# A change to a kernel

A Trainium2 kernel in Tile. Each change is traced through the code before it is run; then its result is given, and at the end why.

## The inputs

From the reference program:

~~~python
D_MODEL = 1024
BATCH = 1
SEQ = 128
DEPTH = 2
DEC_BATCH = 1
DEC_SEQ = 512
PAST_LEN = 256
GRID_W = 64
N_MIXERS = 2
N_HYENA_LAYERS = (DEPTH + 1) // 2
N_ATTN_LAYERS = DEPTH // 2
N_HEADS = 8
N_KV_HEADS = 2
HEAD_DIM = 128
QKV_DIM = (N_HEADS + 2 * N_KV_HEADS) * HEAD_DIM
Q_BLOCK = 128
ROPE_THETA = 10000.0
QK_EPS = 1e-6
HYENA_ORDER = 2
POS_EMB_DIM = 33
FILTER_WIDTH = 64
N_INNER_MLPS = 2
FAST_DECAY_PCT = 0.3
SLOW_DECAY_PCT = 1.5
DECAY_TARGET = 1e-2
MOD_SHIFT = 0.0
D_FF = 2816
LN_EPS = 1e-5
N_MOD = 6
DN_ALPHA = (2 * DEPTH) ** 0.25
DN_BETA = (8 * DEPTH) ** -0.25
kernel_name = 'hybrid_hyena_gqa_diffusion_step'
F32 = jnp.float32
~~~

The reference program's inputs, by name, type and shape:

~~~text
x_prompt: float32 [1, 128, 1024]
x_sample: float32 [1, 512, 1024]
cache_k: float32 [1, 1, 256, 2, 128]
cache_v: float32 [1, 1, 256, 2, 128]
c: float32 [1, 1024]
c_ctx: float32 [1024]
w_mod: float32 [2, 1024, 6144]
b_mod: float32 [2, 6144]
ln_g: float32 [2, 2, 1024]
ln_b: float32 [2, 2, 1024]
hy_in_w: float32 [1, 1024, 3072]
hy_in_b: float32 [1, 3072]
hy_short_w: float32 [1, 3, 3072]
hy_short_b: float32 [1, 3072]
hy_pos_w1: float32 [1, 33, 64]
hy_pos_b1: float32 [1, 64]
hy_pos_w2: float32 [1, 2, 64, 64]
hy_pos_b2: float32 [1, 2, 64]
hy_pos_wout: float32 [1, 64, 2048]
hy_freq: float32 [1, 64]
hy_filt_bias: float32 [1, 1024]
hy_out_w: float32 [1, 1024, 1024]
hy_out_b: float32 [1, 1024]
at_qkv_w: float32 [1, 1024, 1536]
at_qkv_b: float32 [1, 1536]
at_q_gain: float32 [1, 128]
at_k_gain: float32 [1, 128]
at_o_w: float32 [1, 1024, 1024]
at_o_b: float32 [1, 1024]
ff_in_w: float32 [2, 1024, 5632]
ff_in_b: float32 [2, 5632]
ff_conv_w: float32 [2, 3, 5632]
ff_conv_b: float32 [2, 5632]
ff_out_w: float32 [2, 2816, 1024]
ff_out_b: float32 [2, 1024]
~~~

## The kernel

This version passes the check below. Parts that the changes do not touch are left out, as marked.

~~~python
import math
from contextlib import ExitStack
import numpy as np
import concourse.bacc as bacc
import concourse.bass as bass
import concourse.tile as tile
from concourse import bass_utils, mybir
from concourse.masks import make_identity
F32 = mybir.dt.float32
F32R = mybir.dt.float32r
AF = mybir.ActivationFunctionType
ALU = mybir.AluOpType
AX = mybir.AxisListType
P = 128
D = 1024
KD = D // P
L = 512
LC = 128
NT = L + LC
FF = 2816
KF = FF // P
WC = 644
WO = 642
C0 = 514
ALPHA = 4.0 ** 0.25
# ... lines 26 to 33 left out
LAT3 = (0, 1, 2)
REST = (3, 4)
ALL5 = (0, 1, 2, 3, 4)
def shape_constants():
    f4 = np.float32
    def pos(n):
# ... lines 40 to 44 left out
        lo, hi = math.log(1e-2) / 1.5, math.log(1e-2) / 0.3
# ... lines 46 to 71 left out
    cols = np.tile(np.arange(64), L // 64).astype(f4)
# ... lines 73 to 81 left out
def laid_out(x):
    def col(a):
        return a.reshape(-1, P).T
    def dup(a):
        return np.concatenate([a, a]).reshape(P, 1)
    parts = [("c", col(x["c"])), ("cc", col(x["c_ctx"])), ("bm0", col(x["b_mod"][0])), ("bm1", col(x["b_mod"][1])),
# ... lines 88 to 95 stand in the diff
    for k, a in parts:
        COLS[k] = (n, n + a.shape[1])
        n += a.shape[1]
    out = {"cols": np.concatenate([a for _, a in parts], 1)}
    fm = np.zeros((P, 4, P), np.float32)
    w1, w2 = x["hy_pos_w1"][0], x["hy_pos_w2"][0]
    for r in range(2):
        fm[64 * r:64 * r + 33, 0, 64 * r:64 * r + 64] = w1
        fm[64 * r:64 * r + 64, 1, 64 * r:64 * r + 64] = w2[0]
        fm[64 * r:64 * r + 64, 2 + r, :] = np.concatenate([w2[1], w2[1]], 1)
# ... lines 106 to 111 stand in the diff
    out["xr"] = xt
    out["w_mod"] = x["w_mod"]
    out["hy_in"] = x["hy_in_w"][0].reshape(KD, P, 12, 256).transpose(2, 1, 0, 3)
    out["ff_in"] = x["ff_in_w"].reshape(2, KD, P, KF, 256).transpose(0, 3, 2, 1, 4)
    out["hy_out"] = x["hy_out_w"][0].reshape(KD, P, D).transpose(1, 0, 2)
    out["at_o"] = x["at_o_w"][0].reshape(KD, P, D).transpose(1, 0, 2)
    out["ff_out"] = x["ff_out_w"].reshape(2, KF, P, 2, 512).transpose(0, 3, 2, 1, 4)
    out["qkv"] = x["at_qkv_w"][0].reshape(KD, P, 3, 512).transpose(2, 1, 0, 3)
    out["qkv_b"] = x["at_qkv_b"]
    g = [x["at_k_gain"][0], x["at_q_gain"][0]]
    out["gains"] = np.concatenate([np.stack([a, a.reshape(64, 2)[:, ::-1].reshape(P)]) for a in g]).reshape(1, 4 * P)
    out["ck"] = x["cache_k"][0, 0].transpose(2, 1, 0)
    out["cv"] = x["cache_v"][0, 0].reshape(2, P, 256).transpose(1, 0, 2)
# ... lines 125 to 130 stand in the diff
        self.n = 0
        self.cst = self.pool(ctx, "cst")
        self.wp = self.pool(ctx, "wp")
        self.sp = self.pool(ctx, "sp")
        self.open_psum()
        self.dram = ctx.enter_context(tc.tile_pool(name="dram", bufs=1, space=bass.MemoryType.DRAM))
    def uid(self, s):
        self.n += 1
        return f"{s}_{self.n}"
    def pool(self, stack, name, side=None, bufs=1, space=None):
        kw = {"space": space} if space else {}
        return stack.enter_context(self.tc.tile_pool(name=name, bufs=bufs, side=side, reuse_waits="tile", **kw))
    def open_psum(self):
        self.psum_stack = ExitStack()
        self.p1 = self.pool(self.psum_stack, "p1", bufs=8, space=bass.MemoryType.PSUM)
    def ps1(self):
        return self.p1.tile([P, 512], F32, tag="p1", name=self.uid("p1"))
    def raw(self, shape):
        return self.wp.tile(shape, F32, tag="raw", name=self.uid("raw"), bufs=3)
# ... lines 150 to 156 stand in the diff
        self.nc.scalar.copy(out=hi, in_=full)
        (lo_eng or self.nc.vector).tensor_tensor(out=lo, in0=full, in1=hi.bitcast(F32), op=ALU.subtract)
    def mm3(self, out, sh, sl, mh, ml, start, stop):
        mm = self.nc.tensor.matmul
        mm(out, lhsT=sh, rhs=mh, start=start, stop=False)
        mm(out, lhsT=sh, rhs=ml, start=False, stop=False)
        mm(out, lhsT=sl, rhs=mh, start=False, stop=stop)
    def vec(self, name):
        a, b = COLS[name]
        return self.cols[:, a:b]
    def setup(self):
        nc, io, cst = self.nc, self.io, self.cst
        self.cols = cst.tile([P, io["cols"].shape[1]], F32, name="cols")
# ... lines 170 to 189 left out
    def ln_g(self, l, j):
        return self.vec("ln_g")[:, (2 * l + j) * 8:(2 * l + j + 1) * 8]
    def ln_b(self, l, j):
        return self.vec("ln_b")[:, (2 * l + j) * 8:(2 * l + j + 1) * 8]
# ... lines 194 to 197 left out
    def mods_units(self, l, rounds):
        nc = self.nc
        for r in rounds:
            ps = None
            for k in range(KD):
                if ps is None:
                    ps = self.ps1()
                raw = self.raw([P, 2048])
                nc.sync.dma_start(out=raw, in_=self.io["w_mod"][l, k * P:(k + 1) * P, r * 2048:(r + 1) * 2048])
                for j in range(4):
                    nc.tensor.matmul(ps[32 * j:32 * j + 32, :], lhsT=self.condT[:, k, :],
                                     rhs=raw[:, j * 512:(j + 1) * 512], start=(k == 0), stop=(k == KD - 1),
                                     skip_group_check=True, tile_position=(0, 32 * j))
                if k == KD - 1:
                    sb = self.small([P, 512])
                    nc.scalar.copy(out=sb, in_=ps)
                    pt = self.ps1()
                    for q in range(4):
                        nc.tensor.transpose(out=pt[:, q * P:(q + 1) * P], in_=sb[:, q * P:(q + 1) * P], identity=self.ident)
                    v = pt.rearrange("p (q j i) -> p i j q", q=4, i=32)
                    for i in range(2):
                        nc.vector.tensor_tensor(
                            out=self.modsT[l][:, i, r * 16:(r + 1) * 16].rearrange("p (j q) -> p j q", q=4),
                            in0=v[:, i], in1=self.vec(f"bm{l}")[:, r * 16:(r + 1) * 16].rearrange("p (j q) -> p j q", q=4),
                            op=ALU.add)
                yield
    def to_dram_rows(self, vecs, n, name):
        nc = self.nc
        ps = self.ps1()
# ... lines 227 to 232 left out
    def derive(self, l):
        nc = self.nc
        v = self.cst.tile([P, 9, 8], F32, tag="derv", name=f"derv{l}", bufs=1)
        tmp = self.cst.tile([P, 8], F32, tag="dtmp", name=f"dtmp{l}", bufs=1)
        for i in range(2):
            nc.vector.tensor_copy(out=v[:, i, :], in_=self.mod(l, i, 2))
            nc.vector.tensor_copy(out=v[:, 2 + i, :], in_=self.mod(l, i, 5))
        nc.vector.tensor_scalar_mul(v[:, 4, :], self.ln_g(l, 0), ALPHA)
        for i in range(2):
            nc.vector.tensor_tensor(out=tmp, in0=self.mod(l, i, 5), in1=self.out_b(l, 1), op=ALU.mult)
            nc.vector.scalar_tensor_tensor(out=v[:, 5 + i, :], in0=self.ln_b(l, 0), scalar=ALPHA, in1=tmp,
                                           op0=ALU.mult, op1=ALU.add)
            if l == 0:
                nc.vector.tensor_tensor(out=v[:, 7 + i, :], in0=self.mod(0, i, 2), in1=self.out_b(0, 0), op=ALU.mult)
        n = 9 if l == 0 else 7
        self.dv = getattr(self, "dv", {})
        self.dv[l] = self.to_dram_rows(v[:, 0:n, :], n, f"dv{l}")
    def derive_next(self):
# ... lines 251 to 258 left out
        self.dn = self.to_dram_rows(v, 3, "dn")
    def h_scalars(self, g, b, l, shift, scale, name):
        nc = self.nc
        a = self.cst.tile([P, 2, 8], F32, name=name + "a")
        s = self.cst.tile([P, 2, 8], F32, name=name + "b")
        for i in range(2):
            nc.vector.tensor_tensor(out=a[:, i], in0=self.mod(l, i, scale), in1=g, op=ALU.mult)
# ... lines 266 to 277 stand in the diff
            return h[0], h[1], slice(i * P, (i + 1) * P)
        return h[2], h[3], slice((i - 3) * P, (i - 2) * P)
    def make_h(self, x, i, h, a, b):
        nc = self.nc
        hh, hl, cs = self.h_part(h, i)
# ... lines 283 to 296 left out
    def rstd(self, var, out, n, eps_col):
# ... lines 298 to 301 left out
        nc.scalar.activation(sd, ve, AF.Sqrt)
        nc.vector.reciprocal(out=out, in_=sd)
        nc.vector.tensor_tensor(out=sd, in0=out, in1=out, op=ALU.mult)
        nc.vector.tensor_tensor(out=sd, in0=sd, in1=ve, op=ALU.mult)
        nc.vector.tensor_scalar(out=sd, in0=sd, scalar1=-0.5, scalar2=1.5, op0=ALU.mult, op1=ALU.add)
        nc.vector.tensor_tensor(out=out, in0=out, in1=sd, op=ALU.mult)
    def residual(self, ps, x, g, n):
        nc = self.nc
        t = self.small([P, 512])
        cs = slice(n * 512, (n + 1) * 512)
        nc.vector.tensor_tensor(out=t, in0=ps, in1=g[:, cs], op=ALU.mult)
        nc.gpsimd.tensor_tensor(out=x[:, cs], in0=x[:, cs], in1=t, op=ALU.add)
    def layer_norm(self, x):
        nc = self.nc
        st = self.tiny([P, 2, 6], "bnst")
        for n in range(2):
            nc.vector.bn_stats(out=st[:, n, :], in_=x[:, n * 512:(n + 1) * 512])
        mv = self.tiny([P, 2], "mv")
        nc.vector.bn_aggr(out=mv, in_=st)
# ... lines 321 to 325 left out
    def fm_load(self, w):
        raw = self.raw([P, KD, 256])
        self.nc.sync.dma_start(out=raw, in_=w)
        return raw
    def fm_weights(self, raw, half):
        wh = self.whl([P, KD, P])
        wl = self.whl([P, KD, P])
        self.split(raw[:, :, half * P:(half + 1) * P], wh, wl, self.nc.gpsimd)
        return wh, wl
    def fm_chunk(self, ws, hh, hl, n):
        ps = self.ps1()
        for k in range(KD):
            self.mm3(ps[:, :n], ws[0][:, k], ws[1][:, k], hh[:, k], hl[:, k], k == 0, k == KD - 1)
        return ps
    def fm_tile(self, raw, half, h):
        ws = self.fm_weights(raw, half)
        return self.fm_chunk(ws, h[0], h[1], 384), self.fm_chunk(ws, h[2], h[3], 256)
    def fm_tiles(self, parts, h, pending):
        ws, a = [], []
        for p in parts:
            ws.append(self.fm_weights(*p))
            a.append(self.fm_chunk(ws[-1], h[0], h[1], 384))
# ... lines 348 to 354 stand in the diff
        bias = vec[:, o:o + 1]
        for dst, src in ((zs[:, 1:385], ps[0][:, 0:384]), (zs[:, 385:513], ps[1][:, 0:128]), (zs[:, 515:643], ps[1][:, 128:256])):
# ... lines 357 to 432 stand in the diff
        a = self.small([P, n])
        for i, w in enumerate(parts):
            ps = self.ps1()
            nc.tensor.matmul(ps[:, 0:320], lhsT=w, rhs=rhs, start=True, stop=True)
            nc.vector.tensor_scalar(out=a[:, 320 * i:320 * i + 320], in0=ps[:, 0:320], scalar1=b, scalar2=freq,
                                    op0=ALU.add, op1=ALU.mult)
        t = self.small([P, n])
# ... lines 440 to 447 left out
    def filter_mlp(self, fp):
        nc, io = self.nc, self.io
# ... lines 450 to 463 left out
    def filter_consts(self, fp):
        nc, io = self.nc, self.io
# ... lines 466 to 473 left out
    def filter_weights(self, fp, g):
        nc, io = self.nc, self.io
        raw = fp.tile([P, 2, 256], F32, tag="wor", name=f"wor{g}", bufs=2)
# ... lines 477 to 488 left out
    def filter_group(self, fp, g, kst, ws):
        nc = self.nc
        sh, sl, dec, fb = ws
        th, tl, tctx = [], [], None
        for t in (4, 0, 1, 2, 3):
# ... lines 494 to 497 left out
            kt = fp.tile([P, 2, 256], F32, tag="kt", name=f"kt{g}_{t}", bufs=3)
# ... lines 499 to 513 left out
        kst[g] = d
        def piece(j):
            return fp.tile([P, 512], F32, tag="K", name=f"K{g}_{j}", bufs=3)
        for part in range(2):
# ... lines 518 to 533 left out
        for part in range(2):
# ... lines 535 to 538 left out
    def first_h(self, h):
        nc = self.nc
        a, b = self.modsT[0][:, :, 8:16], self.modsT[0][:, :, 0:8]
        for k0 in range(0, KD, 3):
            m = min(3, KD - k0)
            raw = self.raw([P, m, NT])
            nc.sync.dma_start(out=raw, in_=self.io["xt"][:, k0:k0 + m])
            for j in range(m):
                k = k0 + j
                full = self.small([P, NT])
                for i, cs in ((0, slice(0, L)), (1, slice(L, NT))):
                    nc.vector.tensor_scalar(out=full[:, cs], in0=raw[:, j, cs], scalar1=a[:, i, k:k + 1],
                                            scalar2=b[:, i, k:k + 1], op0=ALU.mult, op1=ALU.add)
                self.split(full[:, 0:384], h[0][:, k], h[1][:, k])
                self.split(full[:, 384:640], h[2][:, k], h[3][:, k], nc.gpsimd if k % 2 else None)
    def hyena(self, h, xy, fill, kst, hy):
        nc, io = self.nc, self.io
        cons = {}
        for nm, key in (("f", "k_fwd"), ("i", "k_inv")):
            ch = hy.tile([P, 2, 2, 256], F32R, name=f"dft{nm}h")
            cl = hy.tile([P, 2, 2, 256], F32R, name=f"dft{nm}l")
            for m in range(2):
                t = self.small([P, 2, 256])
                nc.sync.dma_start(out=t, in_=io[key][:, m])
                self.split(t, ch[:, m], cl[:, m])
# ... lines 564 to 573 left out
        def conv(part, g, half, ps=None):
# ... lines 575 to 577 left out
            return self.conv_tile(ps, self.vec("hv"), part * 8 + 2 * g + half, 24)
        class Group:
            pass
        def begin(g):
            q = Group()
            q.eo, q.uc = {}, {}
            q.K = hy.tile([P, 5, 512], F32, tag="K", name=f"Kr{g}")
# ... lines 585 to 591 stand in the diff
            nc.vector.tensor_tensor(out=uc, in0=t1[:, C0:WO], in1=tv[:, C0:WO], op=ALU.mult)
            eo = hy.tile([P, 2, 256], F32, tag="eo", name=self.uid("eo"), bufs=2)
            nc.vector.tensor_tensor(out=eo[:, 0], in0=u[:, 0], in1=u[:, 1], op=ALU.add)
# ... lines 595 to 614 left out
        def spectrum(g, q):
            eh, el, ec = q.e
            K = q.K
            zh = hy.tile([P, 4, 2, 256], F32R, tag="zh", name=self.uid("zh"))
            zl = hy.tile([P, 4, 2, 256], F32R, tag="zl", name=self.uid("zl"))
            def dft(out, m, b0):
                for f in range(2):
                    fs = slice(f * P, (f + 1) * P)
                    for t in range(2):
# ... lines 624 to 631 stand in the diff
                self.split(m1, zh[:, o].rearrange("p f c -> p (f c)"), zl[:, o].rearrange("p f c -> p (f c)"))
            pa = [self.ps1(), self.ps1()]
            dft(pa[0], 0, 0)
            dft(pa[1], 1, 2)
            product(0, 0, pa[0], 2, pa[1], ALU.add)
            product(3, 0, pa[1], 2, pa[0], ALU.subtract)
            pb = [self.ps1(), self.ps1()]
            dft(pb[0], 0, 2)
            dft(pb[1], 1, 0)
            product(2, 1, pb[0], 3, pb[1], ALU.add)
            product(1, 1, pb[1], 3, pb[0], ALU.subtract)
            pc = self.ps1()
# ... lines 644 to 651 stand in the diff
            nc.vector.tensor_tensor(out=m1[:, 1], in0=pc[:, 0:256], in1=ki, op=ALU.mult)
            nc.vector.tensor_tensor(out=m2[:, 1], in0=pc[:, 256:512], in1=kr, op=ALU.mult)
            nc.vector.tensor_tensor(out=yc[:, 0], in0=m1[:, 0], in1=m2[:, 0], op=ALU.add)
            nc.vector.tensor_tensor(out=yc[:, 1], in0=m1[:, 1], in1=m2[:, 1], op=ALU.subtract)
            return zh, zl, yc
        def inverse(g, z, x0s):
            zh, zl, yc = z
            for half in range(2):
                ct = 2 * g + half
                cs = slice(half * P, (half + 1) * P)
                ps, pc = self.ps1(), self.ps1()
                for dst, z0 in ((0, 0), (1, 2)):
                    out = ps[:, dst * 256:(dst + 1) * 256]
                    for m in range(2):
                        for f in range(2):
                            self.mm3(out, zh[:, z0 + m, f, cs], zl[:, z0 + m, f, cs], ih[:, m, f], il[:, m, f],
# ... lines 668 to 676 stand in the diff
                nc.vector.tensor_tensor(out=xy[:, ct, 0:512:2], in0=ye[:, 0], in1=x0[:, 0:512:2], op=ALU.mult)
                nc.vector.tensor_tensor(out=xy[:, ct, 511:0:-2], in0=ye[:, 1], in1=x0[:, 511:0:-2], op=ALU.mult)
                nc.vector.tensor_tensor(out=xy[:, ct, 512:640], in0=pc[:, 0:LC], in1=x0[:, C0:WO], op=ALU.mult)
        z, x0s = {}, {}
        for g in range(4):
            q = begin(g)
            if g == 0:
                first = self.fm_tiles([tile_of(1, 0, 0), tile_of(2, 0, 0), tile_of(1, 0, 1)], h, [])
            else:
                first = [None] * 3
            t1 = conv(1, g, 0, first[0])
            tv = conv(2, g, 0, first[1])
            gated(q, 0, t1, tv)
# ... lines 690 to 692 left out
            turn(q, 0)
            tv = conv(2, g, 1)
            gated(q, 1, t1, tv)
            x0s[g] = [conv(0, g, 0)]
            turn(q, 1)
            x0s[g].append(conv(0, g, 1))
            z[g] = spectrum(g, q)
        for _ in fill:
            pass
        return lambda: inverse(3, z[3], x0s[3])
    def ffn_in(self, l, h, hid, fill, pending):
        nc = self.nc
        w = self.io["ff_in"][l]
        for j in range(0, KF, 2):
            rg = self.fm_load(w[j // 2])
            rv = self.fm_load(w[11 + j // 2])
            parts = [(rg, 0), (rv, 0), (rg, 1), (rv, 1)]
            got = self.fm_tiles(parts[:3], h, pending) if j == 0 else []
            for half in range(2):
                o = j + half
# ... lines 713 to 722 stand in the diff
    def attention(self, h, hstack, ap, oT, outs, pending, after):
        nc, io, tc = self.nc, self.io, self.tc
        kTh = ap.tile([P, 2, 768], F32R, name="kTh")
# ... lines 726 to 731 left out
        st = ExitStack()
        rp = self.pool(st, "rope")
        qb = rp.tile([P, 1536], F32, name="qkvb")
# ... lines 735 to 741 stand in the diff
            nc.sync.dma_start(out=g.rearrange("p a d -> p (a d)"), in_=io["gains"].broadcast_to([P, 4 * P]))
            for t, nm in enumerate(("k", "q")):
                ta = rp.tile([P, 4, P], F32, name=f"{nm}ta")
                tb = rp.tile([P, 4, P], F32, name=f"{nm}tb")
                nc.gpsimd.tensor_tensor(out=ta, in0=cs, in1=g[:, 2 * t:2 * t + 1].broadcast_to([P, 4, P]), op=ALU.mult)
                nc.gpsimd.tensor_tensor(out=tb, in0=sn, in1=g[:, 2 * t + 1:2 * t + 2].broadcast_to([P, 4, P]), op=ALU.mult)
                gains.append(g[:, 2 * t:2 * t + 1])
                tabs.append((ta, tb))
        def caches():
# ... lines 751 to 756 left out
        def act(k, toks):
            r = {}
            for i in toks:
                hh, hl, c = self.h_part(h, i)
                r[i] = (hh[:, k, c], hl[:, k, c])
            return r
        zb = {}
        def biased(c0):
            def done(i, ps):
                z = self.small([P, 4, P])
                nc.vector.tensor_tensor(out=z.rearrange("p h d -> p (h d)"), in0=ps[0], in1=qb[:, c0:c0 + 512], op=ALU.add)
                zb[c0, i] = z
            return done
        def normed(z, nh, i, isk):
            sq = self.small([P, nh, P])
            ss = self.tiny([P, 4], "ss")
            for j in range(nh):
                nc.scalar.activation(sq[:, j], z[:, j], AF.Square, accum_out=ss[:, j:j + 1])
            nc.vector.tensor_scalar_mul(ss[:, 0:nh], ss[:, 0:nh], 1.0 / P)
            rs = self.tiny([P, nh, 1], f"rs{nh}")
            self.rstd(ss[:, 0:nh], rs.rearrange("p h o -> p (h o)"), nh, 1)
            nc.vector.tensor_tensor(out=z, in0=z, in1=rs.broadcast_to([P, nh, P]), op=ALU.mult)
            if i == 4:
                nc.vector.tensor_tensor(out=z, in0=z, in1=gains[isk].broadcast_to([P, nh, P]), op=ALU.mult)
# ... lines 781 to 793 left out
        def kv_norm(i):
# ... lines 795 to 804 left out
        def kv_turn(i):
# ... lines 806 to 810 left out
        def q_norm(n, i):
            normed(zb[n * 512, i], 4, i, 1)
        def q_turn(n, i):
            v = turn_heads(zb.pop((n * 512, i)), 4)
            nc.scalar.copy(out=qT[:, 4 * n:4 * n + 4, i * P:(i + 1) * P], in_=v)
        def plan(*items):
            d = {}
            for k, f, *a in items:
                d.setdefault(k, []).append(lambda f=f, a=a: f(*a))
# ... lines 820 to 834 stand in the diff
            pp = self.pool(st2, "pp", side="right", bufs=2)
            sp2 = self.pool(st2, "sp2", bufs=2, space=bass.MemoryType.PSUM)
            self.p1 = self.pool(st2, "spt", bufs=4, space=bass.MemoryType.PSUM)
            def context_scores(grp):
                ps = self.ps1().rearrange("p (h t) -> p h t", h=4)
                pr = pp.tile([P, 4, P], F32, tag="pc", name=self.uid("pc"), bufs=1)
# ... lines 841 to 854 left out
            def context_values(grp):
                po = self.ps1()
                nc.tensor.matmul(po, lhsT=vc[:, grp * P:(grp + 1) * P], rhs=zb["t", grp], start=True, stop=True)
                nc.scalar.copy(out=oT[:, 4 * grp:4 * grp + 4, 512:640], in_=po.rearrange("p (h t) -> p h t", h=4))
            heads = {}
# ... lines 860 to 866 stand in the diff
                s = sp2.tile([P, 2, 512], F32, tag="s", name=self.uid("s"))
                for j in range(2):
                    ks = slice(j * 384, (j + 1) * 384)
                    self.mm3(s[:, j, 0:384], qh[:, qs], ql[:, qs], kTh[:, hd // 4, ks], kTl[:, hd // 4, ks], True, True)
                pr = pp.tile([P, 2, 384], F32, tag="pr", name=self.uid("pr"), bufs=3)
# ... lines 872 to 878 left out
            def turned(u, pr, ph, pl):
                for b in range(2):
# ... lines 881 to 884 left out
                    cs = slice((u % 2) * P, (u % 2 + 1) * P)
                    self.split(v, ph[:, 3 * b:3 * b + 3, cs], pl[:, 3 * b:3 * b + 3, cs])
            def values(u, ph, pl):
                hd, qh = u // 4, (u % 4) // 2
# ... lines 889 to 897 left out
            late = None
            for u in range(32):
# ... lines 900 to 907 left out
                if late:
                    values(*late)
                    late = None
                if u % 2 == 1:
                    late = (u, ph, pl)
            values(*late)
        self.open_psum()
    def run(self, outs):
        nc, tc, io = self.nc, self.tc, self.io
        self.setup()
        hstack, xyst, hyst = (ExitStack() for _ in range(3))
        h = self.open_h(hstack)
        kst = {}
        with ExitStack() as st:
# ... lines 922 to 927 left out
            ws = self.filter_weights(fp, 0)
            for _ in m0:
                pass
            for g in range(4):
                nxt = self.filter_weights(fp, g + 1) if g < 3 else None
                self.filter_group(fp, g, kst, ws)
                ws = nxt
                if g == 1:
                    self.first_h(h)
        xyp = self.pool(xyst, "xyp")
        xy = xyp.tile([P, KD, NT], F32, name="xy")
        hy = self.pool(hyst, "hy")
        last = self.hyena(h, xy, self.mods_units(0, (1, 2)), kst, hy)
        hstack.close()
        self.derive(0)
        xp = self.pool(self.ctx, "xp", side="right")
# ... lines 944 to 954 stand in the diff
        with ExitStack() as st:
            gp = self.pool(st, "gbp", side="right")
            gb = [gp.tile([P, D], F32, name=f"gb{i}") for i in range(2)]
            for i in range(2):
# ... lines 959 to 980 stand in the diff
            hst = ExitStack()
            hid = self.pool(hst, f"hid{l}").tile([P, KF, WO], F32, name=f"hid{l}")
            self.ffn_in(l, env["h"], hid, self.mods_units(1, (0, 1, 2)) if l == 0 else iter(()), pending)
            hstack.close()
            if l == 0:
                self.derive(1)
                self.derive_next()
            act = self.act_split(lambda k: hid[:, k], {0: 0, 1: P, 2: 2 * P, 3: 3 * P, 4: C0})
# ... lines 989 to 995 stand in the diff
                y2 = env["bc"].tile([P, D], F32, name="lnb")
                nc.sync.dma_start(out=y2, in_=io["ln_b"].broadcast_to([P, D]))
                def final(i, x):
# ... lines 999 to 1005 stand in the diff
            if l == 1:
                break
            ast = ExitStack()
            oT = self.pool(ast, "oTp").tile([P, 8, NT], F32, name="oT")
# ... lines 1010 to 1018 stand in the diff
        self.psum_stack.close()
_OUTS = [(LC, D), (L, D), (LC, 256), (LC, 256)]
def kernel(**inputs):
# ... lines 1022 to 1025 left out
    io = {n[3:]: nc.dram_tensor(n, a.shape, mybir.dt.from_np(a.dtype), kind="ExternalInput").ap() for n, a in arrays.items()}
    outs = [nc.dram_tensor(f"out_{i}", s, F32, kind="ExternalOutput").ap() for i, s in enumerate(_OUTS)]
# ... lines 1028 to 1033 left out
~~~

## The check

Each version is built for the chip and then run in the instruction-level simulator with its race detector on. The run must end, and the outputs must be finite and agree with the reference within bounds. A version can fail by a data race, a semaphore race, a deadlock, NaN or inf, wrong values, a read of memory that it has not written, or a refusal by the build. The simulator fills memory that was never written with NaN and refuses most reads of bytes that still belong to an earlier tile. Tile gives a tile its slot at its first write; tiles of one tag take their slots in the order in which the code first writes them, while other ready work may be reordered; a deadlock over slots is found when the kernel is built.

## Change 1, to the kernel above

~~~diff
--- before.py
+++ after.py
@@ -88,8 +88,6 @@
              ("hv", np.concatenate([col(x["hy_in_b"]), col(x["hy_short_w"]), col(x["hy_short_b"])], 1)),
              ("ln_g", col(x["ln_g"])), ("ln_b", col(x["ln_b"])),
              ("hob", col(x["hy_out_b"])), ("aob", col(x["at_o_b"])), ("fob", col(x["ff_out_b"]))]
-    for l in range(2):
-        parts.append((f"fv{l}", np.concatenate([col(x["ff_in_b"][l]), col(x["ff_conv_w"][l]), col(x["ff_conv_b"][l])], 1)))
     parts += [("fb0", dup(x["hy_pos_b1"][0])), ("fb1", dup(x["hy_pos_b2"][0, 0])), ("fb2", dup(x["hy_pos_b2"][0, 1])),
               ("freq", dup(x["hy_freq"][0]))]
     n = 0
@@ -106,6 +104,8 @@
     out["fmat"] = fm
     wo = x["hy_pos_wout"][0].reshape(64, 2, 4, 256).transpose(0, 2, 1, 3)
     out["wout"] = np.concatenate([wo, wo], 0)
+    out["fv"] = np.stack([np.concatenate([col(x["ff_in_b"][l]), col(x["ff_conv_w"][l]), col(x["ff_conv_b"][l])], 1)
+                          for l in range(2)])
     out["filt_bias"] = x["hy_filt_bias"]
     xt = np.concatenate([x["x_sample"][0], x["x_prompt"][0]], 0)
     out["xt"] = xt.T.reshape(KD, P, NT).transpose(1, 0, 2)
@@ -125,6 +125,46 @@
     out["ln_g"] = x["ln_g"][1, 1].reshape(1, D)
     out["ln_b"] = x["ln_b"][1, 1].reshape(1, D)
     return out
+class TokenPass:
+    def __init__(self, b, act, kt, w, nn, toks, lo_eng):
+        self.b, self.act, self.kt, self.w, self.nn, self.toks, self.lo_eng = b, act, kt, w, nn, toks, lo_eng
+        self.rk, self.wk = 4 // nn, 2 // nn
+        self.parts, self.ws = {}, {}
+        self.raw = None
+        self.next = 0
+    def prep(self, k):
+        b = self.b
+        while self.next <= min(k, self.kt - 1):
+            n = self.next
+            if n % self.rk == 0:
+                m = min(self.rk, self.kt - n)
+                self.raw = b.raw([P, m, self.nn * 512])
+                b.nc.sync.dma_start(out=self.raw, in_=self.w[:, n:n + m, :])
+            if n % self.wk == 0:
+                m = min(self.wk, self.kt - n)
+                self.cur = b.whl([P, m, self.nn * 512]), b.whl([P, m, self.nn * 512])
+                b.split(self.raw[:, n % self.rk:n % self.rk + m, :], *self.cur, self.lo_eng)
+            self.ws[n] = self.cur
+            self.parts[n] = self.act(n, self.toks)
+            self.next += 1
+    def run(self, done, hooks, follow=None, ahead=1):
+        b, kt, nn = self.b, self.kt, self.nn
+        outs = {(i, n): b.ps1() for i in self.toks for n in range(nn)}
+        for k in range(kt):
+            self.prep(k)
+            for f in hooks.get(k, ()):
+                f()
+            self.prep(k + ahead)
+            if follow and k + ahead >= kt:
+                follow.prep(k + ahead - kt)
+            parts, (wh, wl) = self.parts.pop(k), self.ws.pop(k)
+            for i in self.toks:
+                ah, al = parts[i]
+                for n in range(nn):
+                    cs = slice(n * 512, (n + 1) * 512)
+                    b.mm3(outs[i, n], ah, al, wh[:, k % self.wk, cs], wl[:, k % self.wk, cs], k == 0, k == kt - 1)
+        for i in self.toks:
+            done(i, [outs[i, n] for n in range(nn)])
 class Build:
     def __init__(self, ctx, tc, io):
         self.ctx, self.tc, self.nc, self.io = ctx, tc, tc.nc, io
@@ -150,7 +190,9 @@
     def whl(self, shape):
         return self.wp.tile(shape, F32R, tag="whl", name=self.uid("whl"), bufs=6)
     def small(self, shape, dt=F32):
-        return self.sp.tile(shape, dt, tag="small", name=self.uid("small"), bufs=7)
+        return self.sp.tile(shape, dt, tag="small", name=self.uid("small"), bufs=5)
+    def act_tile(self, shape, dt=F32R):
+        return self.sp.tile(shape, dt, tag="act", name=self.uid("act"), bufs=4)
     def tiny(self, shape, tag):
         return self.cst.tile(shape, F32, tag=tag, name=self.uid(tag), bufs=2)
     def split(self, full, hi, lo, lo_eng=None):
@@ -266,12 +308,15 @@
             nc.vector.tensor_tensor(out=s[:, i], in0=self.mod(l, i, scale), in1=b, op=ALU.mult)
             nc.vector.tensor_tensor(out=s[:, i], in0=s[:, i], in1=self.mod(l, i, shift), op=ALU.add)
         return a, s
-    def bcast(self, pool, dram_row):
-        t = pool.tile([P, D], F32, tag="bc", name=self.uid("bc"), bufs=3)
+    def bcast(self, pool, dram_row, bufs=3):
+        t = pool.tile([P, D], F32, tag="bc", name=self.uid("bc"), bufs=bufs)
         self.nc.sync.dma_start(out=t, in_=dram_row.broadcast_to([P, D]))
         return t
-    def open_h(self, stack):
+    def open_h(self, stack, ffn=None):
         hp = self.pool(stack, self.uid("hp"), side="right")
+        if ffn is not None:
+            self.fv = hp.tile([P, 220], F32, name=f"fv{ffn}")
+            self.nc.sync.dma_start(out=self.fv, in_=self.io["fv"][ffn])
         return tuple(hp.tile([P, KD, n], F32R, name=self.uid(s)) for s, n in (("hhA", 384), ("hlA", 384), ("hhB", 256), ("hlB", 256)))
     def h_part(self, h, i):
         if i < 3:
@@ -348,7 +393,7 @@
             if pending:
                 pending.pop(0)()
         return [(x, self.fm_chunk(w, h[2], h[3], 256)) for x, w in zip(a, ws)]
-    def conv_tile(self, ps, vec, o, stride):
+    def conv_tile(self, ps, vec, o, stride, odd=False):
         nc = self.nc
         zs = self.zs[self.nz % 3]
         self.nz += 1
@@ -357,76 +402,56 @@
             nc.scalar.activation(dst, src, AF.Identity, bias=bias)
         w = [vec[:, stride * (1 + t) + o:stride * (1 + t) + o + 1] for t in range(3)]
         cb = vec[:, 4 * stride + o:4 * stride + o + 1]
-        t = self.small([P, WO])
+        t = self.act_tile([P, WO], F32) if odd else self.small([P, WO])
         nc.gpsimd.tensor_scalar(out=t, in0=zs[:, 1:1 + WO], scalar1=w[1], scalar2=cb, op0=ALU.mult, op1=ALU.add)
         nc.vector.scalar_tensor_tensor(out=t, in0=zs[:, 0:WO], scalar=w[0], in1=t, op0=ALU.mult, op1=ALU.add)
         nc.vector.scalar_tensor_tensor(out=t, in0=zs[:, 2:2 + WO], scalar=w[2], in1=t, op0=ALU.mult, op1=ALU.add)
         return t
-    def tm_pass(self, act, kt, w, nn, toks, done, lo_eng, hooks={}):
-        nc = self.nc
-        outs = {(i, n): self.ps1() for i in toks for n in range(nn)}
-        cols = nn * 512
-        rk, wk = 4 // nn, 2 // nn
-        raw = wh = wl = None
-        for k in range(kt):
-            for f in hooks.get(k, ()):
-                f()
-            if k % rk == 0:
-                m = min(rk, kt - k)
-                raw = self.raw([P, m, cols])
-                nc.sync.dma_start(out=raw, in_=w[:, k:k + m, :])
-            if k % wk == 0:
-                m = min(wk, kt - k)
-                wh = self.whl([P, m, cols])
-                wl = self.whl([P, m, cols])
-                self.split(raw[:, k % rk:k % rk + m, :], wh, wl, lo_eng)
-            parts = act(k, toks)
-            for i in toks:
-                ah, al = parts[i]
-                for n in range(nn):
-                    cs = slice(n * 512, (n + 1) * 512)
-                    self.mm3(outs[i, n], ah, al, wh[:, k % wk, cs], wl[:, k % wk, cs], k == 0, k == kt - 1)
-        for i in toks:
-            done(i, [outs[i, n] for n in range(nn)])
+    def tm_pass(self, act, kt, w, nn, toks, lo_eng):
+        return TokenPass(self, act, kt, w, nn, toks, lo_eng)
     def act_split(self, full, offs, eng=None):
         def act(k, toks):
             lo = offs[toks[0]]
             hi = offs[toks[-1]] + P
             src = full(k)[:, lo:hi]
-            th = self.small([P, hi - lo], F32R)
-            tl = self.small([P, hi - lo], F32R)
+            th = self.act_tile([P, hi - lo])
+            tl = self.act_tile([P, hi - lo])
             self.split(src, th, tl, eng if toks == LAT3 else None)
             return {i: (th[:, offs[i] - lo:offs[i] - lo + P], tl[:, offs[i] - lo:offs[i] - lo + P]) for i in toks}
         return act
-    def out_projection(self, act, kt, w, xs, gates, finish, hooks=None):
+    def out_passes(self, act, kt, w):
         v, g = self.nc.vector, self.nc.gpsimd
-        def half0(i, ps):
-            self.residual(ps[0], xs[i], gates()[1 if i == 4 else 0], 0)
-        def done(i, ps):
+        if kt == KD:
+            return [self.tm_pass(act, kt, w, 2, LAT3, v), self.tm_pass(act, kt, w, 2, REST, v)]
+        return [self.tm_pass(act, kt, w[0], 1, ALL5, v), self.tm_pass(act, kt, w[1], 1, LAT3, v),
+                self.tm_pass(act, kt, w[1], 1, REST, g)]
+    def out_projection(self, passes, xs, gates, finish, hooks=None):
+        def done(i, ps, n0=None):
             for n, p in enumerate(ps):
-                self.residual(p, xs[i], gates()[1 if i == 4 else 0], n + 2 - len(ps))
-        if kt == KD:
-            wl, nn, at, e1 = w, 2, (0, 2, 4, 6), g
+                self.residual(p, xs[i], gates()[1 if i == 4 else 0], n if n0 is None else n0)
+        if len(passes) == 2:
+            last, at = done, (0, 2, 4, 6)
         else:
-            wl, nn, at, e1 = w[1], 1, (0, 5, 10, 15), v
-            self.tm_pass(act, kt, w[0], 1, ALL5, half0, v)
-        self.tm_pass(act, kt, wl, nn, LAT3, done, e1, hooks or {})
+            def last(i, ps):
+                done(i, ps, 1)
+            at = (0, 5, 10, 15)
+            passes[0].run(done, {}, passes[1])
+        passes[-2].run(last, hooks or {}, passes[-1])
         steps = {k: [] for k in at}
         for i in range(3):
             steps[at[i]].append(lambda i=i: self.layer_norm(xs[i]))
             steps[at[i + 1]].append(lambda i=i: finish(i, xs[i]))
-        self.tm_pass(act, kt, wl, nn, REST, done, g, steps)
+        passes[-1].run(last, steps)
         for i in REST:
             self.layer_norm(xs[i])
         return [lambda i=i: finish(i, xs[i]) for i in REST]
-    def carry(self, bst, xs, row):
-        nc = self.nc
-        bc = self.pool(bst, self.uid("vb"))
-        v1 = self.bcast(bc, row(0))
-        v2 = [self.bcast(bc, row(1 + i)) for i in range(2)]
-        for i, x in enumerate(xs):
-            nc.gpsimd.tensor_tensor(out=x, in0=x, in1=v1, op=ALU.mult)
-            nc.gpsimd.tensor_tensor(out=x, in0=x, in1=v2[1 if i == 4 else 0], op=ALU.add)
+    def carry(self, xs, row):
+        with ExitStack() as st:
+            bc = self.pool(st, self.uid("vb"))
+            for r, op, part in ((0, ALU.mult, xs), (1, ALU.add, xs[:4]), (2, ALU.add, xs[4:])):
+                t = self.bcast(bc, row(r), 1)
+                for x in part:
+                    self.nc.gpsimd.tensor_tensor(out=x, in0=x, in1=t, op=op)
     def sin_layer(self, parts, rhs, b, freq):
         nc = self.nc
         n = len(parts) * 320
@@ -585,7 +610,7 @@
             nc.sync.dma_start(out=q.K, in_=kst[g])
             return q
         def gated(q, half, t1, tv):
-            u = self.small([P, 2, 256])
+            u = self.act_tile([P, 2, 256], F32)
             nc.vector.tensor_tensor(out=u[:, 0], in0=t1[:, 0:512:2], in1=tv[:, 0:512:2], op=ALU.mult)
             nc.vector.tensor_tensor(out=u[:, 1], in0=t1[:, 511:0:-2], in1=tv[:, 511:0:-2], op=ALU.mult)
             uc = hy.tile([P, P], F32, tag="uc", name=self.uid("uc"), bufs=2)
@@ -624,8 +649,8 @@
                         self.mm3(out[:, f * 256:(f + 1) * 256], fh[:, m, t, fs], fl[:, m, t, fs],
                                  eh[:, b0 + t], el[:, b0 + t], t == 0, t == 1)
             def product(o, ka, a, kb, b, op):
-                m1 = hy.tile([P, 512], F32, tag="m", name=self.uid("m"), bufs=3)
-                m2 = hy.tile([P, 512], F32, tag="m", name=self.uid("m"), bufs=3)
+                m1 = self.act_tile([P, 512], F32)
+                m2 = self.act_tile([P, 512], F32)
                 nc.vector.tensor_tensor(out=m1, in0=a, in1=K[:, ka], op=ALU.mult)
                 nc.vector.tensor_tensor(out=m2, in0=b, in1=K[:, kb], op=ALU.mult)
                 nc.vector.tensor_tensor(out=m1, in0=m1, in1=m2, op=op)
@@ -644,8 +669,8 @@
             for m in range(2):
                 nc.tensor.matmul(pc[:, m * 256:(m + 1) * 256], lhsT=cd[:, m], rhs=ec, start=True, stop=True)
             yc = hy.tile([P, 2, 256], F32, tag="yc", name=self.uid("yc"))
-            m1 = hy.tile([P, 2, 256], F32, tag="m", name=self.uid("m"), bufs=3)
-            m2 = hy.tile([P, 2, 256], F32, tag="m", name=self.uid("m"), bufs=3)
+            m1 = self.act_tile([P, 2, 256], F32)
+            m2 = self.act_tile([P, 2, 256], F32)
             kr, ki = K[:, 4, 0:256], K[:, 4, 256:512]
             nc.vector.tensor_tensor(out=m1[:, 0], in0=pc[:, 0:256], in1=kr, op=ALU.mult)
             nc.vector.tensor_tensor(out=m2[:, 0], in0=pc[:, 256:512], in1=ki, op=ALU.mult)
@@ -668,9 +693,9 @@
                                      m == 0 and f == 0, m == 1 and f == 1)
                 for m in range(2):
                     nc.tensor.matmul(pc[:, 0:LC], lhsT=yc[:, m, cs], rhs=cd[:, 2 + m], start=(m == 0), stop=(m == 1))
-                T = self.small([P, 256])
+                T = self.act_tile([P, 256], F32)
                 nc.scalar.copy(out=T, in_=ps[:, 256:512])
-                ye = self.small([P, 2, 256])
+                ye = self.act_tile([P, 2, 256], F32)
                 nc.vector.tensor_tensor(out=ye[:, 0], in0=ps[:, 0:256], in1=T, op=ALU.add)
                 nc.vector.tensor_tensor(out=ye[:, 1], in0=ps[:, 0:256], in1=T, op=ALU.subtract)
                 x0 = x0s[half]
@@ -713,10 +738,10 @@
                 pg, pv = (got[2 * half + t] if 2 * half + t < len(got) else None for t in range(2))
                 pg = pg or self.fm_tile(rg, half, h)
                 next(fill, None)
-                tg = self.conv_tile(pg, self.vec(f"fv{l}"), o, 44)
+                tg = self.conv_tile(pg, self.fv, o, 44)
                 nc.scalar.activation(tg, tg, AF.Gelu_apprx_tanh)
                 pv = pv or self.fm_tile(rv, half, h)
-                tv = self.conv_tile(pv, self.vec(f"fv{l}"), 22 + o, 44)
+                tv = self.conv_tile(pv, self.fv, 22 + o, 44, True)
                 nc.vector.tensor_tensor(out=hid[:, o, :], in0=tg, in1=tv, op=ALU.mult)
         for _ in fill:
             pass
@@ -735,7 +760,7 @@
         gains, tabs = [], []
         def prepare():
             nc.sync.dma_start(out=qb, in_=io["qkv_b"].broadcast_to([P, 1536]))
-            cs, sn = self.small([P, 4, P]), self.small([P, 4, P])
+            cs, sn = self.act_tile([P, 4, P], F32), self.act_tile([P, 4, P], F32)
             nc.sync.dma_start(out=cs, in_=io["k_rope"][:, 0])
             nc.sync.dma_start(out=sn, in_=io["k_rope"][:, 1])
             g = rp.tile([P, 4, P], F32, name="gains")
@@ -820,15 +845,12 @@
             return d
         w = io["qkv"]
         v = nc.vector
-        self.tm_pass(act, KD, w[2], 1, LAT3, biased(1024), v,
-                     plan((2, pending[0]), (3, prepare), (4, pending[1]), (6, caches)))
-        self.tm_pass(act, KD, w[2], 1, REST, biased(1024), v,
-                     plan((0, kv_norm, 0), (2, kv_norm, 1), (3, kv_turn, 0), (4, kv_norm, 2), (6, kv_turn, 1)))
-        self.tm_pass(act, KD, w[0], 1, ALL5, biased(0), v,
-                     plan((0, kv_norm, 3), (1, kv_turn, 2), (1, kv_norm, 4), (2, kv_turn, 3), (3, kv_turn, 4)))
-        self.tm_pass(act, KD, w[1], 1, ALL5, biased(512), v,
-                     plan((0, q_norm, 0, 0), (1, q_norm, 0, 1), (2, q_turn, 0, 0), (2, q_norm, 0, 2), (3, q_turn, 0, 1),
-                          (3, q_norm, 0, 3), (4, q_turn, 0, 2), (4, q_norm, 0, 4), (5, q_turn, 0, 3), (6, q_turn, 0, 4)))
+        ps = [self.tm_pass(act, KD, w[c], 1, toks, v) for c, toks in ((2, LAT3), (2, REST), (0, ALL5), (1, ALL5))]
+        ps[0].run(biased(1024), plan((2, pending[0]), (3, prepare), (4, pending[1]), (6, caches)), ps[1])
+        ps[1].run(biased(1024), plan((0, kv_norm, 0), (2, kv_norm, 1), (3, kv_turn, 0), (4, kv_norm, 2), (6, kv_turn, 1)), ps[2])
+        ps[2].run(biased(0), plan((0, kv_norm, 3), (1, kv_turn, 2), (1, kv_norm, 4), (2, kv_turn, 3), (3, kv_turn, 4)), ps[3])
+        ps[3].run(biased(512), plan((0, q_norm, 0, 0), (1, q_norm, 0, 1), (2, q_turn, 0, 0), (2, q_norm, 0, 2), (3, q_turn, 0, 1),
+                                    (3, q_norm, 0, 3), (4, q_turn, 0, 2), (4, q_norm, 0, 4), (5, q_turn, 0, 3), (6, q_turn, 0, 4)))
         hstack.close()
         self.psum_stack.close()
         with ExitStack() as st2:
@@ -860,7 +882,7 @@
             def scores(u):
                 hd, qb = divmod(u, 4)
                 if qb == 0:
-                    heads[hd] = [pp.tile([P, 512], F32R, tag=t, name=self.uid(t)) for t in ("qh", "ql")]
+                    heads[hd] = [self.act_tile([P, 512]) for _ in range(2)]
                     self.split(qT[:, hd, 0:512], *heads[hd])
                 qh, ql = heads[hd]
                 qs = slice(qb * P, (qb + 1) * P)
@@ -944,11 +966,11 @@
         xs = [xp.tile([P, D], F32, name=f"x{i}") for i in range(5)]
         hstack, bst = ExitStack(), ExitStack()
         env = {}
-        def open_ln(dram, row, fields):
+        def open_ln(dram, row, fields, ffn=None):
             env["bc"] = self.pool(bst, self.uid("bc"))
-            env["gates"] = [self.bcast(env["bc"], dram[row + i:row + i + 1, :]) for i in range(2)]
+            env["gates"] = [self.bcast(env["bc"], dram[row + i:row + i + 1, :], 2 if fields else 3) for i in range(2)]
             if fields:
-                env["h"] = self.open_h(hstack)
+                env["h"] = self.open_h(hstack, ffn)
                 env["a"], env["b"] = self.h_scalars(*fields)
         def finish(i, x):
             self.make_h(x, i, env["h"], env["a"], env["b"])
@@ -959,22 +981,20 @@
                 nc.sync.dma_start(out=gb[i], in_=self.dv[0][7 + i:8 + i, :].broadcast_to([P, D]))
             for i in range(5):
                 nc.sync.dma_start(out=xs[i], in_=io["xr"][i * P:(i + 1) * P, :])
-                nc.gpsimd.tensor_scalar(out=xs[i], in0=xs[i], scalar1=ALPHA, scalar2=0.0, op0=ALU.mult, op1=ALU.add)
-                nc.gpsimd.tensor_tensor(out=xs[i], in0=xs[i], in1=gb[1 if i == 4 else 0], op=ALU.add)
+                nc.vector.scalar_tensor_tensor(out=xs[i], in0=xs[i], scalar=ALPHA, in1=gb[1 if i == 4 else 0],
+                                               op0=ALU.mult, op1=ALU.add)
         def hook():
             last()
             hyst.close()
-            open_ln(self.dv[0], 0, (self.ln_g(0, 0), self.ln_b(0, 0), 0, 3, 4, "s01"))
-        act = self.act_split(lambda k: xy[:, k], {i: i * P for i in range(5)}, nc.gpsimd)
-        pending = self.out_projection(act, KD, io["hy_out"], xs, lambda: env["gates"], finish, {6: [hook]})
+            open_ln(self.dv[0], 0, (self.ln_g(0, 0), self.ln_b(0, 0), 0, 3, 4, "s01"), 0)
+        act = self.act_split(lambda k: xy[:, k], {i: i * P for i in range(5)})
+        pending = self.out_projection(self.out_passes(act, KD, io["hy_out"]), xs, lambda: env["gates"], finish, {6: [hook]})
         bst.close()
         xyst.close()
         def then_carry(pending, row):
             def both(f=pending[-1]):
                 f()
-                st = ExitStack()
-                self.carry(st, xs, row)
-                st.close()
+                self.carry(xs, row)
             return pending[:-1] + [both]
         pending = then_carry(pending, lambda i: self.dv[0][4 + i:5 + i, :])
         for l in range(2):
@@ -989,7 +1009,7 @@
             w = io["ff_out"][l]
             if l == 0:
                 open_ln(self.dv[0], 2, (self.ln_g(0, 1), self.ln_b(0, 1), 1, 0, 1, "s10"))
-                pending = self.out_projection(act, KF, w, xs, lambda: env["gates"], finish)
+                pending = self.out_projection(self.out_passes(act, KF, w), xs, lambda: env["gates"], finish)
             else:
                 open_ln(self.dv[1], 2, None)
                 y1 = self.bcast(env["bc"], io["ln_g"])
@@ -999,7 +1019,7 @@
                     nc.vector.tensor_tensor(out=x, in0=x, in1=y1, op=ALU.mult)
                     nc.vector.tensor_tensor(out=x, in0=x, in1=y2, op=ALU.add)
                     nc.sync.dma_start(out=outs[0] if i == 4 else outs[1][i * P:(i + 1) * P, :], in_=x)
-                for f in self.out_projection(act, KF, w, xs, lambda: env["gates"], final):
+                for f in self.out_projection(self.out_passes(act, KF, w), xs, lambda: env["gates"], final):
                     f()
             bst.close()
             hst.close()
@@ -1010,9 +1030,9 @@
             with ExitStack() as st:
                 self.attention(env["h"], hstack, self.pool(st, "ap"), oT, outs, pending,
                                lambda: then_carry([lambda: None], lambda i: self.dn[i:i + 1, :])[0]())
-            open_ln(self.dv[1], 0, (self.ln_g(1, 0), self.ln_b(1, 0), 1, 3, 4, "s11"))
+            open_ln(self.dv[1], 0, (self.ln_g(1, 0), self.ln_b(1, 0), 1, 3, 4, "s11"), 1)
             act = self.act_split(lambda k: oT[:, k], {i: i * P for i in range(5)})
-            pending = self.out_projection(act, KD, io["at_o"], xs, lambda: env["gates"], finish)
+            pending = self.out_projection(self.out_passes(act, KD, io["at_o"]), xs, lambda: env["gates"], finish)
             pending = then_carry(pending, lambda i: self.dv[1][4 + i:5 + i, :])
             bst.close()
             ast.close()
~~~

### Trace

1. The hunks in order.
- `laid_out`: `fv0`, `fv1` leave `cols` and become DRAM input `fv`.
- `TokenPass` replaces `tm_pass`. It loads one k ahead and into the following pass (tags `raw` 3, `whl` 6, `p1` 8).
- `small` drops from 7 slots to 5; new tag `act` has 4.
- `bcast` takes `bufs`; `open_h` loads `self.fv` [128,220].
- `conv_tile`: odd results go to `act`.
- `act_split`: `th`, `tl` go to `act`.
- `out_passes`, `out_projection`: chained passes, new `lo_eng`.
- `carry`: one `bc` slot.
- `gated`, `product`, context product, `inverse`: temporaries go to `act`.
- `ffn_in` reads `self.fv`.
- `prepare`: `cs`, `sn` go to `act`.
- Attention passes are chained; `scores` puts `qh`, `ql` on `act`.
- `open_ln`: `bc` with 2 or 3 slots, `ffn` passed on.
- `xs` scaling becomes one VectorE instruction; hook and calls updated.

2. Is `fv` written before it is read? Its width is 44 + 132 + 44 = 220, which agrees with stride 44 (last column 4·44 + 43 = 219). `open_ln(..., "s01"), 0)` and `"s11"), 1)` load it before each `ffn_in`. `hstack.close()` follows `ffn_in`, so the tile outlives its reads.

3. Does the prefetch read data before it is written? In the `hy_out` LAT3 pass the order at k=6 is `self.prep(k)`, hooks, `self.prep(k + ahead)`. `prep(6)` was already traced at k=5 through `self.prep(k + ahead)`, and it calls `self.act(6, self.toks)`, which reads `xy[:, 6]`, columns 0:384.

4. Who writes `xy[:, 6]`? `inverse(g, ...)` writes `xy[:, ct, ...]` with `ct = 2 * g + half`. For g=3 that gives ct 6 and 7. `hyena` ends with `return lambda: inverse(3, z[3], x0s[3])`, and `hook` calls it as `last()`. The hook is passed as `{6: [hook]}`.
- Before the change, `for f in hooks.get(k, ())` ran at the top of trip k=6, ahead of `parts = act(k, toks)`. The write of ct 6 was traced before its read.
- After the change, `passes[-2].run(last, hooks or {}, passes[-1])` runs as follows. k=0: prep(0), prep(1). k=4: prep(5). k=5: prep(5) does nothing, there is no hook, and `self.prep(6)` traces `self.split(src, th, tl, ...)` on `xy[:, 6][:, 0:384]`. k=6: the hook writes `xy[:, 6]` and `xy[:, 7]`, then prep(7) reads ct 7 correctly.
- The key is still 6 in the new line `finish, {6: [hook]})`, and `run` has the default `ahead=1`, which no caller overrides.

5. Could an earlier write cover `xy[:, 6]`? Lines 690 to 692 are left out; they must hold the `inverse` of earlier groups. The only printed writes to `xy` are the three lines in `inverse`. `z[3]` is formed as the last act of the loop, so an `inverse` inside trip g can reach g-1 at most, which is ct 0 to 5. Planes 6 and 7 are first written in the hook. The read `nc.scalar.copy(out=hi, in_=full)` at k=5 therefore has no traced writer of those bytes. Dependencies follow trace order, so the later write in `inverse` is held behind this read as write-after-read. The read comes first on every schedule.

6. What do those bytes hold? `xyp = self.pool(xyst, "xyp")` opens just after the `with` block of the filter pool closes, on the same default side. Plane 6 starts 6·640·4 = 15360 bytes into the tile and the read covers 1536 bytes per partition. The bytes are either still those of a filter tile, in which case the simulator refuses the read, or never written, in which case they hold the simulator's NaN fill. Lines 922 to 927 are left out, so the placement cannot be fixed. Both cases are a read of memory that this tile has not written.

7. Does a slot deadlock at build come first, on `act` in the passes? Each prep takes 2 slots. At trip k, parts k and k+1 are live, which makes 4. prep(k+2) is traced after the matmuls of k, which free 2. At the last trip, `follow.prep(0)` adds 2 beside parts 7, again 4. At the hook, parts 6 hold 2 slots until the matmuls of k=6, which are traced after the hook. `inverse` needs `T` and `ye`, the other 2, and half 1 reuses them once half 0's VectorE reads end. prep(7) follows on those freed slots, so no cycle forms.

8. PSUM at the hook: LAT3 with nn=2 holds 6 banks, and `ps, pc` take the remaining 2. Half 1 waits only for half 0's reads. The REST pass takes 4 banks: 2 are free and 2 come back after `done`, which is traced before its matmuls. For `ff_out`, ALL5 holds 5 and LAT3 takes 3, a total of 8.

9. `whl` and `raw`. With nn=2, wk=1 and rk=2, pairs k and k+1 make 4 of 6 slots. With nn=1, wk=2 and rk=4, the current and next pairs also make 4. For kt=22, n=20 gives raw m=2 and whl m=2, slice 0:2, inside the shape. `raw` has at most 2 of 3 live.

10. `act` in `hyena`. `u` is released after the `eo` reads. Each `product` uses 2 slots and is released by its `split`; the context pair uses 2. On `small`, `x0s[g]` holds 2 until `inverse(g)`, plus t1, tv and the next t1, which is 5 of 5. For g=3, `x0s[3]` holds 2 until the hook, and the pass before it no longer draws on `small`. The exact position of the left-out `inverse` call decides the peak and is not printed.

11. `small` in attention. After ps[0], `zb` holds 3. In ps[1], kv_norm adds `sq` for 4, and kv_turn 0 and 1 free two. `done` adds 2, giving 3 live (tokens 2, 3, 4). All three are turned by hook 3 of ps[2], before `biased(0)` takes 5. The first `q_norm` then needs `sq = self.small([P, nh, P])` at hook 0 of ps[3].

12. Does that sixth tile have a slot? The five `z` tiles `zb[0, 0..4]` are written in `done` of ps[2]. `zb[0,0]` is released only by `q_turn`, at hook 2. `q_turn` reads `z` after `normed` scales it by `rs`, which depends on `ss`, which is the `accum_out` of `nc.scalar.activation(sq[:, j], z[:, j], AF.Square, ...)`. That instruction is the first write of `sq` and needs a `small` slot. `def small` now has `bufs=5`, and all five are held by `z` tiles whose release passes through their own `sq`. `done` runs for all of ALL5 and `biased` calls `self.small([P, 4, P])` for each, in tag order before `sq`. `normed` is not in the diff and still uses `small`. With 7 slots, 2 were spare; with 5, none is. This is a cycle made of printed lines only.

13. `carry` with one slot reloads after each group's GpSimd reads, a plain chain. `bc` with 3 slots holds two gates and `y1`, while `lnb` has its own tag. `prepare` fills `act` to 4 beside the activations and is released by its GpSimd products. The new `scalar_tensor_tensor` has both SBUF inputs starting at partition 0, and it is legal.

14. Weighing. Two faults hold on every schedule: the early read of `xy[:, 6]` (steps 4 to 6) and the `small` cycle at `q_norm(0, 0)` (step 12). The read would show only in the simulator. A deadlock over slots is found when the kernel is built, before any run. The forecast is a deadlock at build, with the unwritten read next in rank.

Verdict before the run: it deadlocks (chance of passing: 3 in 100).

### Result

The version deadlocked.

~~~text
DeadlockException: Deadlock detected!
Tile small_1225_8875 (needed by I-8877, InstActivation from kernel.py::799) is waiting for a slot of tag 'small' of pool 'sp' (bufs=5); all of that tag's slots are held by small_1215_8860, small_1216_8862, small_1217_8864, small_1218_8866, small_1219_8868.
Tile raw_1621_10852 (needed by I-10853, InstDMACopy from kernel.py::142) is waiting for a slot of tag 'raw' of pool 'wp' (bufs=3); all of that tag's slots are held by raw_1594_10690, raw_1603_10744, raw_1612_10798.
Tile whl_1599_10718 (needed by I-10720, InstTensorCopy from kernel.py::199) is waiting for a slot of tag 'whl' of pool 'wp' (bufs=6); all of that tag's slots are held by whl_1586_10656, whl_1587_10657, whl_1590_10664, whl_1591_10665, whl_1595_10692, whl_1596_10693.
If the tiles on a line above must be live at the same time, raise bufs= for their tag or give some of them another tag.
  line 1048, in kernel: with tile.TileContext(nc) as tc, ExitStack() as ctx:
~~~

## Trying a fix

Step 12 found this: small_1225_8875 is the first sq of ps[3], small_1215_8860 to small_1219_8868 the five z tiles, bufs=5. The raw and whl waits likely sit downstream. Splitting z over small and act keeps two small slots spare. Steps 4 to 6 require an earlier hook.

~~~diff
--- before.py
+++ after.py
@@ -789,5 +789,5 @@
         def biased(c0):
             def done(i, ps):
-                z = self.small([P, 4, P])
+                z = self.small([P, 4, P]) if i < 3 else self.act_tile([P, 4, P], F32)
                 nc.vector.tensor_tensor(out=z.rearrange("p h d -> p (h d)"), in0=ps[0], in1=qb[:, c0:c0 + 512], op=ALU.add)
                 zb[c0, i] = z
@@ -989,5 +989,5 @@
             open_ln(self.dv[0], 0, (self.ln_g(0, 0), self.ln_b(0, 0), 0, 3, 4, "s01"), 0)
         act = self.act_split(lambda k: xy[:, k], {i: i * P for i in range(5)})
-        pending = self.out_projection(self.out_passes(act, KD, io["hy_out"]), xs, lambda: env["gates"], finish, {6: [hook]})
+        pending = self.out_projection(self.out_passes(act, KD, io["hy_out"]), xs, lambda: env["gates"], finish, {5: [hook]})
         bst.close()
         xyst.close()
~~~

Three z tiles stay on small and two on act, so small again has two spare slots and no slots are added. On act, two z tiles and one head's pair make four. The hook at k=5 writes xy planes 6 and 7 before prep(6), with two act slots left for T and ye. Remaining risk: left-out users of small, or a deadlock later in attention. Chance of passing: 75 in 100.

The patched version passed the check.

The run confirms that both edits together build and pass; the patched version was not run on a chip. It cures the slot cycle and keeps `bufs=5`. The hook's move was not tested alone, so the early read is not proven by a run. The patch gives up two `act` slots while `z` tiles 3 and 4 live, which can delay a second head's pair, and one trip of room before the hook.

## Why change 1 failed

The message shows five held slots and a sixth tile waiting, and the printed lines give the rule: when every slot of a tag is held by tiles whose release needs one more tile of that tag, no order of the work can go on. What protected these lines before was `bufs=7`: `normed` stood unchanged, and two slots were left beyond the five `z` tiles.

The trace's second fault has its own rule: a read takes its dependency from writes traced before it, so a read moved one trip ahead is safe only if its producer is still traced before the read's new place; here the hook was not, and had to move too. Before the change, the hook at k=6 was traced ahead of `parts = act(k, toks)` of the same trip.

On a chip. The build stops while the instructions are being ordered, so no program exists and nothing reaches a chip.

The trace in hindsight. Step 12 decided it, and step 14 ranked the build deadlock above the early read. One sentence of step 13 is false: `prepare` does not fill `act` to 4 beside the activations, because the attention `act` reads `h` directly and takes no tile of that tag, so `cs` and `sn` take 2 of the 4 slots. The false sentence did not affect the verdict. That the attention passes take no activations from `act` is why the patched version finds room there for two `z` tiles. Steps 5 and 6 rested on left-out lines (the earlier `inverse` call, the filter pool's placement), step 10 left the `small` peak open for that reason, and steps 11 and 12 assumed the bodies of `kv_norm`, `kv_turn` and `turn_heads`. The pass shows that the counts of steps 7, 8 and 10 hid no further deadlock in the patched version.

To carry over. When a change lowers `bufs` of a shared tag, count the tiles kept across passes in containers such as `zb`, and check whether an unchanged helper on their release path asks for another tile of the same tag. When loads are moved one trip ahead, recheck every hook key that produces the data they read.
